# Early modulation pipeline recut into four column-pair steps: w_ada column order, early loads, shift/scale stages and the interleaved v projection

A Trainium2 kernel in raw Bass, reviewed for correctness before it was run.

## The reference

~~~python
import functools
import jax, jax.numpy as jnp
from jax import lax
import numpy as np
D_MODEL = 1024
BATCH = 1
SEQ = 128
DEPTH = 1
DEC_BATCH = 1
DEC_SEQ = 256
PAST_LEN = 128
GRID_W = 64
H_A = 8
DH_A = 64
D_A = H_A * DH_A
WIN_H_MAX = 8
WIN_W = 16
KEY_BLOCK_W = 2 * WIN_W
D_CONV = 512
CONV_W = 3
H_C = 4
DK_C = 128
DV_C = 128
D_CK = H_C * DK_C
D_CV = H_C * DV_C
CHUNK = 16
N_EXPERTS = 64
N_GROUPS = 8
EXPERTS_PER_GROUP = N_EXPERTS // N_GROUPS
TOPK_GROUPS = 4
TOP_K = 8
D_EXPERT = 256
D_SHARED = 256
ROUTED_SCALE = 2.5
N_MOD = 6
EPS = 1e-6
NEG_BIG = -1e30
LOG_FLOOR = 1e-30
SPLIT_SIZES = (D_A, D_A, D_A, D_CONV, D_CONV, D_CONV, D_CK, D_CK, D_CK, D_CV, D_CV, D_MODEL, D_MODEL, D_MODEL)
D_IN = 3 * D_A + 3 * D_CONV + 3 * D_CK + 2 * D_CV + 3 * D_MODEL
kernel_name = 'hybrid_diffusion_na_conv_hgrn2_moe_step'
def rmsnorm(x, g):
    xf = x.astype(jnp.float32)
    y = xf * lax.rsqrt(jnp.mean(xf * xf, axis=-1, keepdims=True) + EPS)
    return (y * g.astype(jnp.float32)).astype(x.dtype)
def lower_bounds(p):
    sm = jax.nn.softmax(p.astype(jnp.float32), axis=0)
    return jnp.cumsum(sm, axis=0) - sm[0:1]
def ctx_attention(q, k, v):
    bsz, t, h, dh = q.shape
    s = jnp.einsum('bqhd,bkhd->bhqk', q, k).astype(jnp.float32) * (dh ** -0.5)
    p = jax.nn.softmax(s, axis=-1).astype(v.dtype)
    return jnp.einsum('bhqk,bkhd->bqhd', p, v).reshape(bsz, t, h * dh)
def na_latent(q, k, v, ck, cv, rpb_l):
    bsz, t, h, dh = q.shape
    rows = t // GRID_W
    kh = min(WIN_H_MAX, rows)
    nbw = GRID_W // WIN_W
    r = np.arange(rows)
    row_idx = np.clip(r - kh // 2, 0, rows - kh)[:, None] + np.arange(kh)[None, :]
    cols = np.arange(GRID_W)
    col_start = np.clip(cols - WIN_W // 2, 0, GRID_W - WIN_W)
    blk_start = np.minimum(col_start[::WIN_W], GRID_W - KEY_BLOCK_W)
    col_idx = blk_start[:, None] + np.arange(KEY_BLOCK_W)[None, :]
    q_cols = cols.reshape(nbw, WIN_W)
    q_start = col_start.reshape(nbw, WIN_W)
    kc = col_idx[:, None, :]
    valid = (kc >= q_start[:, :, None]) & (kc < q_start[:, :, None] + WIN_W)
    dc_idx = np.clip(kc - q_cols[:, :, None] + WIN_W - 1, 0, 2 * WIN_W - 2)
    dr_idx = row_idx - r[:, None] + WIN_H_MAX - 1
    bias = rpb_l[:, dr_idx[:, None, None, :, None], dc_idx[None, :, :, None, :]]
    bias = jnp.where(valid[None, None, :, :, None, :], bias.astype(jnp.float32), NEG_BIG)
    bias = bias.transpose(1, 2, 0, 3, 4, 5).reshape(rows, nbw, h, WIN_W, kh * KEY_BLOCK_W)
    ri = row_idx[:, None, :, None]
    ci = col_idx[None, :, None, :]
    kg = k.reshape(bsz, rows, GRID_W, h, dh)
    vg = v.reshape(bsz, rows, GRID_W, h, dh)
    n_lat = kh * KEY_BLOCK_W
    k_blk = kg[:, ri, ci].reshape(bsz, rows, nbw, n_lat, h, dh)
    v_blk = vg[:, ri, ci].reshape(bsz, rows, nbw, n_lat, h, dh)
    qb = q.reshape(bsz, rows, nbw, WIN_W, h, dh)
    scale = dh ** -0.5
    s_lat = jnp.einsum('brjqhd,brjnhd->brjhqn', qb, k_blk).astype(jnp.float32) * scale + bias
    s_ctx = jnp.einsum('brjqhd,bchd->brjhqc', qb, ck).astype(jnp.float32) * scale
    p = jax.nn.softmax(jnp.concatenate([s_lat, s_ctx], axis=-1), axis=-1).astype(v.dtype)
    o = (jnp.einsum('brjhqn,brjnhd->brjqhd', p[..., :n_lat], v_blk)
         + jnp.einsum('brjhqc,bchd->brjqhd', p[..., n_lat:], cv))
    return o.reshape(bsz, t, h * dh)
def conv_branch(u, gb, gc, w):
    z = gc * u
    zp = jnp.pad(z, ((0, 0), (1, 1), (0, 0)))
    y = w[0] * zp[:, :-2] + w[1] * zp[:, 1:-1] + w[2] * zp[:, 2:]
    return gb * y
def gla_chunk(q, k, v, logf, s0):
    bsz, t, h, dk = q.shape
    dv = v.shape[-1]
    n = t // CHUNK
    def blk(a):
        return a.reshape(bsz, n, CHUNK, h, a.shape[-1]).transpose(0, 3, 1, 2, 4)
    q, k, v, logf = blk(q), blk(k), blk(v), blk(logf)
    b = jnp.cumsum(logf, axis=3)
    causal = np.tril(np.ones((CHUNK, CHUNK), dtype=bool))
    diff = b[:, :, :, :, None, :] - b[:, :, :, None, :, :]
    decay = jnp.exp(jnp.where(causal[:, :, None], diff, NEG_BIG))
    attn = jnp.einsum('bhntd,bhnsd,bhntsd->bhnts', q, k, decay)
    o_intra = jnp.einsum('bhnts,bhnsv->bhntv', attn, v)
    b_last = b[:, :, :, -1:, :]
    kv = jnp.einsum('bhnsd,bhnsv->bhndv', k * jnp.exp(b_last - b), v)
    chunk_decay = jnp.exp(b_last[:, :, :, 0, :])
    def step(s, inp):
        dec, kv_n = inp
        return dec[..., None] * s + kv_n, s
    s_final, s_prev = lax.scan(step, s0, (jnp.moveaxis(chunk_decay, 2, 0), jnp.moveaxis(kv, 2, 0)))
    o_inter = jnp.einsum('bhntd,nbhdv->bhntv', q * jnp.exp(b), s_prev)
    o = (o_intra + o_inter).transpose(0, 2, 3, 1, 4).reshape(bsz, t, h, dv)
    return o, s_final
def hgrn_branch(q, zf, zb, i, og, lb_f, lb_b, norm_g, s0f, s0b):
    bsz, t, _ = q.shape
    f32 = jnp.float32
    qh = q.astype(f32).reshape(bsz, t, H_C, DK_C)
    vh = i.astype(f32).reshape(bsz, t, H_C, DV_C)
    def gates(z, lb):
        z = z.astype(f32).reshape(bsz, t, H_C, DK_C)
        lb = lb.reshape(H_C, DK_C)
        logf = jnp.logaddexp(jnp.log1p(-lb) + jax.nn.log_sigmoid(z), jnp.log(jnp.maximum(lb, LOG_FLOOR)))
        key = (1.0 - lb) * jax.nn.sigmoid(-z)
        return logf, key
    lf_f, k_f = gates(zf, lb_f)
    lf_b, k_b = gates(zb, lb_b)
    o_f, s_f = gla_chunk(qh, k_f, vh, lf_f, s0f)
    rev = lambda a: jnp.flip(a, axis=1)
    o_b, s_b = gla_chunk(rev(qh), rev(k_b), rev(vh), rev(lf_b), s0b)
    o = o_f + rev(o_b)
    o = o * lax.rsqrt(jnp.mean(o * o, axis=-1, keepdims=True) + EPS) * norm_g.astype(f32).reshape(H_C, DV_C)
    o = o.reshape(bsz, t, D_CV) * jax.nn.silu(og.astype(f32))
    return o.astype(q.dtype), s_f, s_b
def moe(x, lp):
    n_tok = x.shape[0]
    s = jax.nn.sigmoid((x @ lp['w_router']).astype(jnp.float32))
    sel = s + lp['b_router'].astype(jnp.float32)
    grp_score = lax.top_k(sel.reshape(n_tok, N_GROUPS, EXPERTS_PER_GROUP), 2)[0].sum(-1)
    _, gidx = lax.top_k(grp_score, TOPK_GROUPS)
    gmask = jax.nn.one_hot(gidx, N_GROUPS, dtype=jnp.float32).sum(-2) > 0
    emask = jnp.repeat(gmask, EXPERTS_PER_GROUP, axis=-1)
    _, eidx = lax.top_k(jnp.where(emask, sel, NEG_BIG), TOP_K)
    w = jnp.take_along_axis(s, eidx, axis=-1)
    w = w / jnp.sum(w, axis=-1, keepdims=True) * ROUTED_SCALE
    combine = jnp.einsum('nk,nke->ne', w, jax.nn.one_hot(eidx, N_EXPERTS, dtype=jnp.float32)).astype(x.dtype)
    hg = jnp.einsum('nd,edf->nef', x, lp['w_gate'])
    hu = jnp.einsum('nd,edf->nef', x, lp['w_up'])
    hid = jax.nn.silu(hg) * hu * combine[:, :, None]
    y = jnp.einsum('nef,efd->nd', hid, lp['w_down'])
    sh = (jax.nn.silu(x @ lp['w_sh_gate']) * (x @ lp['w_sh_up'])) @ lp['w_sh_down']
    return y + sh
def trunk_layer(h, ada, lp, attend, s0f, s0b):
    bsz, t, _ = h.shape
    sh1, sc1, g1, sh2, sc2, g2 = jnp.split(ada, N_MOD, axis=-1)
    n = rmsnorm(h, lp['norm1_g']) * (1 + sc1) + sh1
    split_idx = np.cumsum(SPLIT_SIZES)[:-1].tolist()
    (qa, ka, va, u, gb, gc, qc, zf, zb, ic, oc, ga, gbr, gcr) = jnp.split(n @ lp['w_in'], split_idx, axis=-1)
    heads = lambda a: a.reshape(bsz, t, H_A, DH_A)
    ka, va = heads(ka), heads(va)
    o_a = attend(heads(qa), ka, va)
    o_b = conv_branch(u, gb, gc, lp['w_conv'])
    o_c, s_f, s_b = hgrn_branch(qc, zf, zb, ic, oc, lp['lb_f'], lp['lb_b'], lp['hgrn_g'], s0f, s0b)
    mix = (jax.nn.sigmoid(ga) * (o_a @ lp['w_br_a'])
           + jax.nn.sigmoid(gbr) * (o_b @ lp['w_br_b'])
           + jax.nn.sigmoid(gcr) * (o_c @ lp['w_br_c'])) @ lp['w_out']
    h = h + g1 * mix
    n2 = rmsnorm(h, lp['norm2_g']) * (1 + sc2) + sh2
    y = moe(n2.reshape(bsz * t, D_MODEL), lp).reshape(bsz, t, D_MODEL)
    h = h + g2 * y
    return h, ka, va, s_f, s_b
def setup_inputs(seed: int = 0) -> dict:
    key = jax.random.key(seed)
    ks = jax.random.split(key, 32)
    f32 = jnp.float32
    nrm = lambda kk, shape, sc: jax.random.normal(kk, shape, f32) * sc
    D = D_MODEL
    return {
        'x_prompt': nrm(ks[0], (BATCH, SEQ, D), 1.0),
        'x_sample': nrm(ks[1], (DEC_BATCH, DEC_SEQ, D), 1.0),
        'cache_k': nrm(ks[2], (DEC_BATCH, DEPTH, PAST_LEN, H_A, DH_A), 1.0),
        'cache_v': nrm(ks[3], (DEC_BATCH, DEPTH, PAST_LEN, H_A, DH_A), 1.0),
        'state_hgrn': nrm(ks[4], (DEC_BATCH, DEPTH, 2, H_C, DK_C, DV_C), 0.5),
        'c': nrm(ks[5], (DEC_BATCH, D), 1.0),
        'c_ctx': nrm(ks[6], (D,), 1.0),
        'norm1_g': 1.0 + nrm(ks[7], (DEPTH, D), 0.01),
        'norm2_g': 1.0 + nrm(ks[8], (DEPTH, D), 0.01),
        'w_ada': nrm(ks[9], (DEPTH, D, N_MOD * D), 0.3 * D ** -0.5),
        'b_ada': nrm(ks[10], (DEPTH, N_MOD * D), 0.01),
        'w_in': nrm(ks[11], (DEPTH, D, D_IN), D ** -0.5),
        'rpb': nrm(ks[12], (DEPTH, H_A, 2 * WIN_H_MAX - 1, 2 * WIN_W - 1), 0.1),
        'w_conv': nrm(ks[13], (DEPTH, CONV_W, D_CONV), CONV_W ** -0.5),
        'lb_fwd': nrm(ks[14], (DEPTH, D_CK), 0.1),
        'lb_bwd': nrm(ks[15], (DEPTH, D_CK), 0.1),
        'hgrn_norm_g': 1.0 + nrm(ks[16], (DEPTH, D_CV), 0.01),
        'w_br_a': nrm(ks[17], (DEPTH, D_A, D), D_A ** -0.5),
        'w_br_b': nrm(ks[18], (DEPTH, D_CONV, D), D_CONV ** -0.5),
        'w_br_c': nrm(ks[19], (DEPTH, D_CV, D), D_CV ** -0.5),
        'w_out': nrm(ks[20], (DEPTH, D, D), D ** -0.5),
        'w_router': nrm(ks[21], (DEPTH, D, N_EXPERTS), D ** -0.5),
        'b_router': nrm(ks[22], (DEPTH, N_EXPERTS), 0.01),
        'w_gate': nrm(ks[23], (DEPTH, N_EXPERTS, D, D_EXPERT), D ** -0.5),
        'w_up': nrm(ks[24], (DEPTH, N_EXPERTS, D, D_EXPERT), D ** -0.5),
        'w_down': nrm(ks[25], (DEPTH, N_EXPERTS, D_EXPERT, D), D_EXPERT ** -0.5),
        'w_sh_gate': nrm(ks[26], (DEPTH, D, D_SHARED), D ** -0.5),
        'w_sh_up': nrm(ks[27], (DEPTH, D, D_SHARED), D ** -0.5),
        'w_sh_down': nrm(ks[28], (DEPTH, D_SHARED, D), D_SHARED ** -0.5),
        'final_norm_g': 1.0 + nrm(ks[29], (D,), 0.01),
    }
def reference(x_prompt, x_sample, cache_k, cache_v, state_hgrn, c, c_ctx, norm1_g, norm2_g, w_ada, b_ada,
              w_in, rpb, w_conv, lb_fwd, lb_bwd, hgrn_norm_g, w_br_a, w_br_b, w_br_c, w_out, w_router,
              b_router, w_gate, w_up, w_down, w_sh_gate, w_sh_up, w_sh_down, final_norm_g):
    f32 = jnp.float32
    lbs_f = lower_bounds(lb_fwd)
    lbs_b = lower_bounds(lb_bwd)
    def layer_params(l):
        return {'norm1_g': norm1_g[l], 'norm2_g': norm2_g[l], 'w_in': w_in[l], 'w_conv': w_conv[l],
                'lb_f': lbs_f[l], 'lb_b': lbs_b[l], 'hgrn_g': hgrn_norm_g[l],
                'w_br_a': w_br_a[l], 'w_br_b': w_br_b[l], 'w_br_c': w_br_c[l], 'w_out': w_out[l],
                'w_router': w_router[l], 'b_router': b_router[l], 'w_gate': w_gate[l], 'w_up': w_up[l],
                'w_down': w_down[l], 'w_sh_gate': w_sh_gate[l], 'w_sh_up': w_sh_up[l], 'w_sh_down': w_sh_down[l]}
    h = x_prompt
    zero_state = jnp.zeros((x_prompt.shape[0], H_C, DK_C, DV_C), f32)
    ks_list, vs_list, st_list = [], [], []
    for l in range(DEPTH):
        ada = jax.nn.silu(c_ctx) @ w_ada[l] + b_ada[l]
        h, k_l, v_l, s_f, s_b = trunk_layer(h, ada, layer_params(l), ctx_attention, zero_state, zero_state)
        ks_list.append(k_l)
        vs_list.append(v_l)
        st_list.append(jnp.stack([s_f, s_b], axis=1))
    y_prompt = rmsnorm(h, final_norm_g)
    new_cache_k = jnp.stack(ks_list, axis=1)
    new_cache_v = jnp.stack(vs_list, axis=1)
    new_state_hgrn = jnp.stack(st_list, axis=1)
    g = x_sample
    for l in range(DEPTH):
        ada = (jax.nn.silu(c) @ w_ada[l] + b_ada[l])[:, None, :]
        attend = functools.partial(na_latent, ck=cache_k[:, l], cv=cache_v[:, l], rpb_l=rpb[l])
        g, _, _, _, _ = trunk_layer(g, ada, layer_params(l), attend,
                                    state_hgrn[:, l, 0].astype(f32), state_hgrn[:, l, 1].astype(f32))
    y_sample = rmsnorm(g, final_norm_g)
    return (y_prompt, y_sample, new_cache_k, new_cache_v, new_state_hgrn)
_drawn_inputs = setup_inputs
def setup_inputs(seed=0):
    import zlib
    import numpy as np
    out = dict(_drawn_inputs(seed))
    spreads = {}
    factors = {'cache_k': 3.963,
     'cache_v': 10.663,
     'state_hgrn': 30.156,
     'norm1_g': 5.281,
     'norm2_g': 14.317,
     'b_ada': 2.895,
     'rpb': 49.465,
     'hgrn_norm_g': 39.192,
     'final_norm_g': 34.444}
    for name, (base, spread) in spreads.items():
        noise = np.random.default_rng([zlib.crc32(name.encode()), seed]).standard_normal(out[name].shape)
        drawn = base * np.exp(spread * noise) if base else spread * noise
        out[name] = __import__('jax').numpy.asarray(drawn.astype(out[name].dtype))
    for name, factor in factors.items():
        out[name] = (out[name] * factor).astype(out[name].dtype)
    return out
~~~

## The kernel before

This version passed the check below.

Parts that the change does not touch are left out, as marked.

~~~python
from contextlib import ExitStack
import numpy as np
import concourse.bass as bass
from concourse import mybir
F32 = mybir.dt.float32
F32R = mybir.dt.float32r
I32 = mybir.dt.int32
U32 = mybir.dt.uint32
ALU = mybir.AluOpType
ACT = mybir.ActivationFunctionType
AX = mybir.AxisListType
P = 128
D = 1024
KD = D // P
NT = 3
T = NT * P
CTX = P
GRID_W = 64
NH, DH = 8, 64
HC = 4
WCH = 512
NE, TOPK, NG, TOPG = 64, 8, 8, 4
DE = 256
ROUTED_SCALE = 2.5
EPS = 1e-6
NEG_BIG = -1e30
LOG_FLOOR = 1e-30
LEVELS = (2, 4, 8, 16, 32, 64, 128)
LATE = ([("src", 1)] + [("br", i) for i in range(4)] + [("src", 2)] + [("br", i) for i in range(4, 8)])
LATE_LOW_AT = {4: [("src", 1), ("br", 0)], 5: [("br", 1)], 6: [("br", 2)], 7: [("br", 3)], 9: [("src", 2)],
               10: [("br", 4)], 12: [("br", 5)], 14: [("br", 6)], 16: [("br", 7)]}
CG = 32
HALF = P // 2
BIG0 = NE
RTAB = P
RPAD = RTAB + 8
UNITS_MAX = NE // 2 * 3
BODY = 12
PASSES = UNITS_MAX // BODY
BR_EARLY = 7
HO_BANK = (6, 4, 5)
SH_BANK = (4, 5, 0)
WS, XGS, AHEAD, GAHEAD = 4, 3, 4, 3
NOWHERE = 4096
TAIL_BANK = (0, 2, 6)
PT_BANK = (4, 6, 7)
K_ID, K_SEL, K_MASK, K_LEV, K_SCAN, K_TRI, K_ONE, K_R128, K_TOK, K_COL, K_T8, K_END, K_SUB = range(13)
K_W = [P, 2 * P, GRID_W, 7 * P, T, P, P, P, NT * 4, 2, NG * NG, 0, RTAB]
K_AT = [sum(K_W[:i]) for i in range(14)]
C_N1, C_N2, C_C, C_ADA, C_LB, C_CONV, C_HG = range(7)
C_W = [KD, KD, 2 * KD, 4 * KD, 2 * HC, 12, HC]
C_AT = [sum(C_W[:i]) for i in range(8)]
def shape_constants():
# ... lines 54 to 63 left out
    put(K_SCAN, np.tile((np.arange(T) % P != 0).astype(np.float32), (P, 1)))
# ... lines 65 to 68 left out
    put(K_R128, np.tile(p[None, :].astype(np.float32), (P, 1)))
# ... lines 70 to 74 left out
    put(K_SUB, np.tile(np.where(r < BIG0, r % 2 * HALF - 1, -1 - P * (r - BIG0))[None].astype(np.float32), (P, 1)))
    g = np.arange(NG)
    put(K_T8, np.tile((g[None, :] < g[:, None]).astype(np.float32).reshape(1, -1), (P, 1)))
    return k
IN_CHUNKS = ["v", "ic", "q", "k", "u", "gb", "gc", "qc", "zf", "zb", "oc"] + [f"g{n}" for n in range(6)]
TOK_CHUNKS = ("v", "ic")
ADA_IN = {name: 4 + n for n, name in enumerate(("qc", "zf", "zb", "oc", "g0", "g1", "g2", "g3"))}
ADA_PLACE = {c: n for n, c in enumerate((4, 5, 10, 11, 6, 7, 8, 9))}
EARLY = 4
STREAM = ([x for n, name in enumerate(IN_CHUNKS)
# ... lines 85 to 88 left out
SLOT_OF = {key: n for n, key in enumerate(STREAM)}
ISSUE = list(range(len(STREAM)))
# ... lines 91 to 93 left out
NSLOT = 3
SPLIT = ("q", "k", "u", "gb", "gc", "qc", "zf", "zb", "oc")
def projection_units():
# ... lines 97 to 99 left out
    for c, name in enumerate(IN_CHUNKS):
        for j in range(NT if name in TOK_CHUNKS else 4):
            units.append((name, c, j))
            if j == 2 and name in ADA_IN:
                units.append(("ada", ADA_IN[name], 0))
    return units
UNITS = projection_units()
AFTER = {}
for _n, (_name, _c, _j) in enumerate(UNITS):
    AFTER[("ada", _c) if _name == "ada" else _name] = _n + 1
FOUR_BANKS = AFTER["zf"]
SPLIT_G = [n for n, (name, c, j) in enumerate(UNITS) if name[0] == "g" and name[1].isdigit()]
def unit_stages(n):
    name, c, j = UNITS[n]
    s = [("unit", n)]
    if n + 1 == AFTER["v"]:
        s.append(("n_low",))
    if n + 3 == AFTER["oc"]:
        s.append(("n_move",))
    if n + 2 == AFTER["oc"]:
        s += [("split_g", SPLIT_G[0]), ("split_g", SPLIT_G[1])]
    if n in SPLIT_G[:-2]:
        s.append(("split_g", SPLIT_G[SPLIT_G.index(n) + 2]))
    nxt = IN_CHUNKS[c + 1] if name != "ada" and c + 1 < len(IN_CHUNKS) else None
    if nxt in SPLIT:
        if name in TOK_CHUNKS and j < 2:
            s.append(("split", nxt, j))
        elif name not in TOK_CHUNKS and j % 2:
            s.append(("split", nxt, j // 2))
    return s
def schedule():
    s = [("csilu",), ("norm1",), ("unit", 0), ("xt", 0), ("modt", 0), ("unit", 1), ("xt", 1), ("modt", 1), ("mods", 0)]
    for k in range(KD):
        s.append(("vk", k))
        if k in (1, 2):
            s.append(("unit", k + 1))
        if k == 3:
            s += [("modt", 2), ("modt", 3), ("mods", 1), ("ic_split",), ("n_high",)]
    att = s_heads = 0
    fill = []
    for n, (name, c, j) in enumerate(UNITS):
        if n < EARLY:
            continue
        if n + 1 > AFTER["zb"]:
            if name == "ada":
                fill[-1] += unit_stages(n)
            else:
                fill.append(unit_stages(n))
            continue
        s += unit_stages(n)
        if n + 1 > AFTER["k"] and att <= NH and j % 2 == 0 and name != "ada":
            if att > 0:
                s.append(("probs_t", att - 1))
            if att < NH:
                s.append(("scores", att))
            att += 1
        elif att > 0 and j % 2 == 1 and name != "ada" and s_heads < att - 1:
            s.append(("values", s_heads))
            s_heads += 1
        if name == "zf":
            s.append(("conv", j))
        if n + 1 == AFTER["k"]:
            s.append(("cache",))
    stages = [(("gates",), 3), (("decays",), 1), (("sums",), 3), (("ops", 0), 1)]
    for i in range(16):
# ... lines 165 to 184 left out
SCHEDULE = schedule()
assert SLOT_OF["sh", 0] % NSLOT == 0
assert [x for x in SCHEDULE if x[0] == "values"][-1][1] == NH - 1
def trunk(nc, x, consts, cols, b_gate, w_ada, w_in, w_br, w_out, rpb, cache_k, cache_v, state, w_router, b_router,
          w_sh_gate, w_sh_up, w_sh_down, w_gate, w_up, w_down, final_g, y, new_k, new_v, new_state):
    ada_rows = nc.dram_tensor("ada_rows", (P // CG, 2, 8 * WCH), F32, kind="Internal").ap()
    gate_rows = nc.dram_tensor("gate_rows", (4 * D,), F32, kind="Internal").ap()
    n2_rows = nc.dram_tensor("n2_rows", (T, D), F32, kind="Internal").ap()
    y_parts = nc.dram_tensor("y_parts", (T * TOPK, D), F32, kind="Internal").ap()
    with ExitStack() as ctx:
        def sb(name, shape, dt=F32):
            return ctx.enter_context(nc.sbuf_tensor(name, shape, dt))
        def sem(name):
            return ctx.enter_context(nc.semaphore(name))
        PS = ctx.enter_context(nc.psum_tensor("PS", [P, 8, 512], F32))
        K = sb("K", [P, K_AT[K_END]])
        C = sb("C", [P, C_AT[7]])
# ... lines 202 to 207 left out
        def with_rounded(name, shape, n):
            with nc.sbuf_tensor(name + "_r", [P, n], F32R) as r:
# ... lines 210 to 219 left out
        ring = bigA[:, :].rearrange("p (s n) -> p s n", s=NSLOT)
        def cut(t, at, shape, names="abcd"):
            n = int(np.prod(shape))
            v = t[:, at:at + n]
# ... lines 224 to 227 left out
        G = cut(bigB, 0, (24, T))
        X = cut(bigB, 0, (NT, D))
        XN = cut(bigB, 3072, (NT, D))
        ADA = bigB[:, 6144:8192]
        EARLY_W = [bigB[:, 9216:13312], bigB[:, 13312:17408], bigB[:, 17408:21504], bigD[:, 0:4096]]
        pair = sel[:, :, 0]
        NHI = cut(bigB_r, 0, (KD, T))
        NLO = cut(nT_r, 0, (KD, T))
        WHI = cut(bigB_r, 3072, (2, KD, 256))
        WLO = cut(bigA_r, 0, (NSLOT, KD, 512))
        NHI2 = cut(bigC_r, 0, (KD, T))
        GHI = [cut(bigC_r, 3072, (KD, P)), cut(bigB_r, 12288, (KD, P))]
        ICH = cut(bigB_r, 13824, (KD, WCH))
        CK = bigB[:, 8192:8704]
        CKO = bigB[:, 8704:9216]
        ATT = 9216
        Q = cut(bigB, ATT, (4, T))
        KT = cut(bigB, ATT + 1536, (4, T))
        V = cut(bigB, ATT + 3072, (NT, 512))
        E = cut(bigB, ATT, (2, 768))
        QX = bigB[:, ATT + 1536:ATT + 2304]
        KX = bigB[:, ATT + 2304:ATT + 3072]
        KH = cut(bigB, ATT, (4, HC, P))
        KHT = cut(bigB, ATT + 2048, (4, HC, P))
        ST2 = cut(bigB, ATT, (2, HC, P))
        XH = cut(bigB, ATT, (NT, D))
        T1 = OQ = bigB[:, ATT + 3072:ATT + 3584]
        FG = bigB[:, ATT + 3584:ATT + 4608]
        UU = cut(bigB, 13824, (4, T))
        AT_ = cut(bigB, 13824, (HC, NT, P))
        OCT = UU
        GB = cut(bigB, 15360, (4, T))
        GC = cut(bigB, 16896, (4, 388))
        ZP = cut(bigB, 18448, (4, 388))
        KEY = cut(bigB, 16896, (2, HC, T))
        QC = cut(bigB, 20000, (HC, T))
        Z = cut(bigB, 21536, (2, HC, T))
        ADA_T = [bigB[:, 7168:7680], bigB[:, 7680:8192]]
        BIAS = cut(bigC, 0, (2, 2, T))
        CV = bigC[:, 1536:2048]
        CKT = cut(bigC, 2048, (4, P))
        SB = cut(bigC, 2560, (3, T))
        PR = cut(bigC, 3712, (3, T))
        PT = cut(bigC, 4864, (3, 2 * P))
        PTC = bigC[:, 5632:5760]
        EB = Z[:, :, :, CTX:T]
        STC = cut(bigC, 2048, (2, HC, P))
        OS = [bigC[:, 3072 + 512 * m:3584 + 512 * m] for m in range(NT)]
        MODP = cut(bigC, 5632, (2, 4, 2 * KD))
        ST = cut(bigC, 4608, (2, HC, P))
        GBC = cut(bigC, 0, (2, 2, D))
        csil_flat = csil[:, :, :].rearrange("p k c -> p (k c)")
        GRC = cut(csil_flat, 0, (8, 16))
        BGC = csil_flat[:, 128:144]
        SRC_H = [None, cut(nT_r, 0, (4, T)), cut(nT_r, 4 * T, (4, T))]
        SRC_L = [None, cut(bigB_r, 15360, (4, T)), cut(bigB_r, 13824, (4, T))]
        BRH = [cut(bigB_r, 16896 + 1024 * i, (4, 2 * P)) for i in range(7)] + [cut(bigB_r, 15360, (4, 2 * P))]
        IC = cut(bigD, 0, (NT, 512))
        OG = cut(bigD, 1536, (HC, T))
        OA = cut(bigD, 3072, (4, T))
        WSLOT = [bigB[:, 0:6144], bigA[:, 6144:12288], bigA[:, 0:6144], bigB[:, 13824:19968]]
        GU_W = [w[:, 0:4096].rearrange("p (g k n) -> p g k n", g=2, k=KD) for w in WSLOT]
        DN_W = [w[:, 4096:6144].rearrange("p (k n) -> p k n", k=2) for w in WSLOT]
# ... lines 291 to 293 left out
        XG = [bigB[:, 19968:20992], bigB[:, 20992:22016], nT_flat[:, 0:D]]
        HID = cut(bigB, 8192, (2, DE))
        HT = cut(bigB, 8704, (2, 2, P))
        HTH = cut(bigB_r, 8704, (2, 2, P))
        HTL = cut(bigB_r, 12288, (2, 2, P))
        DNH = cut(bigC_r, 0, (2, D))
        DNL = [cut(bigB_r, 4096, (2, D)), cut(bigA_r, 10240, (2, D))]
        SHO = [bigC[:, 0:D], bigC[:, D:2 * D], nT_flat[:, 2 * D:3 * D]]
        XT = cut(bigB, 6144, (2, KD, P))
        YS = cut(bigB, 22016, (2, D))
        HS = cut(bigB, 24064, (2, DE))
        WR = cut(bigD, 0, (KD, NE))
        BR = bigD[:, 512:576]
        SG = cut(bigD, 576, (NT, NE))
        SE = cut(bigD, 768, (NT, NE))
        SM = cut(bigD, 960, (NT, NE))
        MK = cut(bigD, 1152, (NT, NE))
        WW = cut(bigD, 1344, (NT, NE))
        M8 = cut(bigD, 1536, (NT, NG, 8))
        GB8 = cut(bigD, 1728, (NT, 8))
        CNT, BIG, END, STA, EON, TMP = (bigD[:, 2112 + 64 * i:2176 + 64 * i] for i in range(6))
        NSM, NBG, STS, STB, RC = (bigD[:, 1536 + 64 * i:1600 + 64 * i] for i in range(5))
        RK = cut(bigD, 1856, (NT, NE))
        TE = cut(bigC, 4864, (7, P))
        TER = cut(bigD, 3808, (NT, P))
        TAB = cut(bigD_r, 2496, (NT, RPAD, 3))
        POSR = cut(bigC, 4864, (NT, RPAD))
        GS = cut(bigD, 4160, (NT, NG))
        GK = cut(bigD, 4184, (NT, NG))
        T8 = cut(bigD, 4208, (NT, 8))
        WSUM = bigD[:, 4232:4235]
        SUBC = bigD[:, 4280:4280 + RTAB]
        RHS = cut(bigD_r, 4408, (2, 2, NT, 4))
        OH = cut(bigC_r, 4096, (2, NT, P))
        WC = bigD[:, 4260:4260 + BODY]
        NCNT = bigD[:, 4272:4273]
        IDX = sb("IDX", [P, BODY, 2], I32)
        ROW = sb("ROW", [1, RTAB + 4], I32)
        YG = ([cut(bigA, i, (2, D)) for i in (0, 2048, 6144, 8192)]
              + [cut(bigB, i, (2, D)) for i in (0, 2048, 6144, 13824, 15872, 19968)]
              + [cut(nT_flat, D, (2, D)), cut(bigD, 0, (2, D))])
        OHT = cut(bigC, 0, (2, NT, P))
        ACC = bigC[:, D:2 * D]
        TOKF = small[:, 92:94]
        SHG = cut(bigA, 0, (KD, 2 * DE))
        SHD = cut(bigA, 4096, (2, D))
        YN = XH
# ... lines 341 to 503 left out
        def half_of(name, half):
            c = IN_CHUNKS.index(name)
            w = slot(("in", c)).rearrange("p (k n) -> p k n", k=KD)
            cols = slice(half * 256, (half + 1) * 256)
            return w[:, :, cols], WLO[:, SLOT_OF["in", c] % NSLOT, :, cols], 2 * SPLIT.index(name) + half
        def gate_unit(n):
            _, c, j = UNITS[n]
            w = slot(("in", c)).rearrange("p (k n) -> p k n", k=KD)
            cols = slice(j * P, (j + 1) * P)
            return w[:, :, cols], WLO[:, SLOT_OF["in", c] % NSLOT, :, cols], SPLIT_G.index(n)
        def unit_count(eng):
# ... lines 515 to 517 left out
        def _(sp):
            sp.dma_start(C[:], cols).then_inc(in_cols, 16)
            wi = w_in.rearrange("(p k) n -> p k n", k=KD)
            wa = w_ada.rearrange("(p k) n -> p k n", k=KD)
            order = {n: i for i, n in enumerate(["q", "k", "v", "u", "gb", "gc", "qc", "zf", "zb", "ic", "oc"])}
            sp.dma_start(K[:, 0:K_AT[K_LEV]], consts[:, 0:K_AT[K_LEV]]).then_inc(in_x, 16)
            for n in ISSUE:
                src, i = STREAM[n]
                if n < 2:
                    for c in (2 * n, 2 * n + 1):
                        sp.dma_start(EARLY_W[c].rearrange("p (k n) -> p k n", k=KD),
                                     wa[:, :, c * WCH:(c + 1) * WCH]).then_inc(early_ada[c], 16)
                if n == NSLOT:
                    sp.dma_start(K[:, K_AT[K_LEV]:K_AT[K_END]], consts[:, K_AT[K_LEV]:K_AT[K_END]]).then_inc(in_small, 16)
                    sp.dma_start(CK, cache_k).then_inc(in_cache, 16)
                    sp.dma_start(CV, cache_v).then_inc(in_cache, 16)
                before = STREAM[n - NSLOT] if n >= NSLOT else ("", 0)
                if n >= NSLOT:
                    free_after(sp, before)
                dst = ring[:, n % NSLOT, :]
                if src == "ada":
                    a = wa[:, :, i * WCH:(i + 1) * WCH]
                    sp.dma_start(dst.rearrange("p (k n) -> p k n", k=KD), a).then_inc(loaded[n % NSLOT], 16)
                elif src == "in":
                    i = order.get(IN_CHUNKS[i], i)
                    a = wi[:, :, i * WCH:(i + 1) * WCH]
                    sp.dma_start(dst.rearrange("p (k n) -> p k n", k=KD), a).then_inc(loaded[n % NSLOT], 16)
                elif src == "br":
                    a = w_br[i].rearrange("(k p) n -> p k n", p=P)
                    sp.dma_start(dst.rearrange("p (k n) -> p k n", k=4), a).then_inc(loaded[n % NSLOT], 16)
                elif src == "out":
                    if i == 0:
# ... lines 550 to 553 left out
                        sp.dma_start(SUBC, consts[:, K_AT[K_SUB]:K_AT[K_SUB] + RTAB]).then_inc(fin_loaded, 16)
                    a = w_out.rearrange("(k p) n -> p k n", p=P)[:, :, i * WCH:(i + 1) * WCH]
                    sp.dma_start(dst.rearrange("p (k n) -> p k n", k=KD), a).then_inc(loaded[n % NSLOT], 16)
                elif src == "sh":
# ... lines 558 to 569 left out
                if before[0] == "ada" and before[1] >= 4:
# ... lines 571 to 573 left out
                    for g in range(P // CG):
                        sp.dma_start(ada_rows[g, :, at:at + WCH], ADA_T[c % 2][CG * g:CG * g + 2, :]).then_inc(ada_out[c % 2], 16)
            wg = w_gate.rearrange("e (p k) n -> e p (k n)", k=KD)
            wu = w_up.rearrange("e (p k) n -> e p (k n)", k=KD)
# ... lines 578 to 628 left out
        def _(act):
# ... lines 630 to 635 left out
            for ev in SCHEDULE:
                st = ev[0]
                if st == "csilu":
                    act.wait_ge(in_cols, 16)
                    act.wait_ge(zeroed, 1)
                    nc.scalar.activation(csil[:, :, 0:2].rearrange("p k v -> p v k"),
                                         cc(C_C).rearrange("p (v k) -> p v k", v=2), ACT.Silu).then_inc(csil_ready, 1)
                elif st == "norm1":
                    act.wait_ge(in_x, 32)
# ... lines 645 to 649 left out
                elif st == "xt":
                    for k in range(4 * ev[1], 4 * ev[1] + 4):
                        act.wait_ge(xnt_ready, k + 1)
                        nc.scalar.activation(nT[:, k, :], PS[:, 2 + k % 4, 0:T], ACT.Copy).then_inc(xt_copied, 1)
                elif st == "unit":
                    n = ev[1]
# ... lines 656 to 809 left out
                elif st == "late_act":
                    b = ev[1]
                    if b == 0:
                        act.wait_ge(ho_ready, NT)
                        act.wait_ge(ada_out[0], 256)
                        act.wait_ge(ada_out[1], 256)
                        act.dma_start(GRC, ada_rows[:, :, 0:4 * WCH].rearrange("g v (p c) -> p (g v) c", c=16)).then_inc(ada_back, 16)
                        for i in range(2):
                            cols = ada_rows[:, :, (4 + 2 * i) * WCH:(6 + 2 * i) * WCH].rearrange("g v (p k) -> p (g v) k", k=KD)
                            act.dma_start(MODP[:, i, :, :].rearrange("p g (v k) -> p (g v) k", v=2), cols).then_inc(ada_back, 16)
                        act.dma_start(XH, x.rearrange("(m p) d -> p m d", p=P)).then_inc(in_xh, 16)
                        act.dma_start(BGC, b_gate[0].rearrange("(p c) -> p c", c=16)).then_inc(bg_loaded, 16)
# ... lines 822 to 854 left out
                    act.wait_ge(wo_taken, 2 * m + 2)
                    nc.scalar.activation(XN2[:, m, :], XH[:, m, :], ACT.Square,
                                         accum_out=small[:, m:m + 1]).then_inc(ssq2, 1)
                    act.wait_ge(ms2, m + 1)
                    nc.scalar.activation(small[:, 8 + m:9 + m], small[:, 4 + m:5 + m], ACT.Sqrt).then_inc(root2, 1)
                    if m == NT - 1:
                        nc.scalar.activation(small[:, 84:85], small[:, 83:84], ACT.Sigmoid)
                elif st == "norm_t" and ev[1] == NT - 1:
                    m = ev[1]
                    act.wait_ge(mod_ready, 3)
                    act.wait_ge(n2_ready, m)
                    act.wait_ge(xnt2, 2 * m + 2)
                    for k in range(4, KD):
                        nc.scalar.activation(nT[:, k, m * P:(m + 1) * P], PS[:, 1, k % 4 * P:(k % 4 + 1) * P], ACT.Identity,
                                             bias=modc[:, 2, 1, k:k + 1], scale=modc[:, 3, 1, k:k + 1]).then_inc(xt_copied, 1)
                elif st == "rows":
                    m = ev[1]
                    for hf in range(2):
                        act.wait_ge(n2t_ready, 2 * m + hf + 1)
# ... lines 874 to 1007 left out
        def _(dve):
# ... lines 1009 to 1019 left out
            def one_hots(turn2, s, b):
                halves = [(0, P, BIG0 + s)] if s < 2 else [(0, HALF, 0), (HALF, P, 1)]
                for h, (lo, hi, at) in enumerate(halves):
                    place = POSR[:, :, bass.ds(turn2 + at, 1)].broadcast_to([P, NT, hi - lo])
                    slots = kc(K_R128)[:, lo:hi].unsqueeze(1).broadcast_to([P, NT, hi - lo])
                    nc.vector.tensor_tensor(OH[:, b, :, lo:hi], slots, place, ALU.is_equal)
                    ins = nc.vector.tensor_copy(RHS[:, b, h, :, 1:4],
                                                TAB[:, :, bass.ds(turn2 + at, 1), :].rearrange("p m o c -> p m (o c)").bitcast(F32))
                ins.then_inc(oh_done, 1)
            def take_index(u, p, s):
                dve.wait_ge(ix_ready, u + 1)
                for h, (lo, hi) in enumerate([(0, P)] if s < 2 else [(0, HALF), (HALF, P)]):
                    ix = PS[lo:hi, 4, 4 * h:4 * h + 4]
                    nc.vector.tensor_reduce(WC[lo:hi, p:p + 1], ix[:, 2:4], AX.X, ALU.add)
                    ins = nc.vector.tensor_scalar(IDX[lo:hi, p, :], ix[:, 0:2], float(NOWHERE), None, ALU.add)
                ins.then_inc(idx_done, 1)
            def modulate(k0):
                for k in range(k0, k0 + 4):
                    dve.wait_ge(xt_copied, k + 1)
                    for v, toks in enumerate((slice(0, CTX), slice(CTX, T))):
                        ins = nc.vector.tensor_scalar(nT[:, k, toks], nT[:, k, toks], modc[:, 1, v, k:k + 1],
                                                      modc[:, 0, v, k:k + 1], ALU.mult, ALU.add)
                        if v == 0:
                            ins.then_inc(dve_order, 1)
                            chain[0] += 1
                        else:
                            ins.then_inc(n_ready, 1)
                if k0 > 0:
                    dve.wait_ge(n_ready, KD)
                    dve.wait_ge(dve_order, chain[0])
            def mod_columns(which, ks, norm, cnt, src):
                n = ks.stop - ks.start
                b = cc(C_ADA).rearrange("p (s k) -> p s k", s=4)
                for s in range(2):
                    link(nc.vector.tensor_tensor(modc[:, which + s, :, ks], src[:, s, :, ks],
                                                 b[:, which + s, ks].unsqueeze(1).broadcast_to([P, 2, n]), ALU.add))
                link(nc.vector.tensor_scalar(modc[:, which + 1, :, ks], modc[:, which + 1, :, ks], 1.0, None, ALU.add))
                nc.vector.tensor_tensor(modc[:, which + 1, :, ks], modc[:, which + 1, :, ks],
                                        norm[:, ks].unsqueeze(1).broadcast_to([P, 2, n]), ALU.mult).then_inc(mod_ready, 1)
                dve.wait_ge(mod_ready, cnt)
            def take_level(i):
                dve.wait_ge(lev_ready, i + 1)
# ... lines 1062 to 1086 left out
            for ev in SCHEDULE:
                st = ev[0]
                if st == "norm1":
                    dve.wait_ge(ssq_done, NT)
                    nc.vector.tensor_scalar(small[:, 4:4 + NT], small[:, 0:NT], 1.0 / D, EPS, ALU.mult, ALU.add).then_inc(ssq_of, 1)
# ... lines 1092 to 1094 left out
                    for m in range(NT):
                        nc.vector.tensor_scalar(XN[:, m, :], X[:, m, :], small[:, 12 + m:13 + m], None, ALU.mult).then_inc(xn_ready, 1)
                elif st == "ic_split":
                    dve.wait_ge(nhi_done, 1)
                    nc.vector.tensor_tensor(WLO[:, SLOT_OF["in", 1] % NSLOT, :, :],
# ... lines 1100 to 1106 left out
                elif st == "split_g":
                    lows.append(ev[1])
                    if SPLIT_G.index(ev[1]) == 2 or SPLIT_G.index(ev[1]) > 20:
                        low_part()
                elif st == "split":
                    w, low, i = half_of(*ev[1:])
                    dve.wait_ge(whi_done, i + 1)
                    nc.vector.tensor_tensor(low, w, WHI[:, i % 2, :, :].bitcast(F32), ALU.subtract).then_inc(wlo_done, 1)
                elif st == "mods":
                    hf = ev[1]
                    dve.wait_ge(in_cols, 16)
                    dve.wait_ge(modt_ready, hf + 1)
                    mod_columns(0, slice(4 * hf, 4 * hf + 4), cc(C_N1), hf + 1,
                                PS[:, 7, 0:32].rearrange("p (s k v) -> p s v k", s=2, v=2))
                    modulate(4 * hf)
                elif st == "scores":
                    h = ev[1]
                    for u in range(3):
                        i = 3 * h + u
                        dve.wait_ge(s_ready, i + 1)
                        if h > 0:
                            dve.wait_ge(exp_ready, 3 * h)
                        if u < 2:
                            dve.wait_ge(bias_masked, 2 * h + 2)
# ... lines 1131 to 1136 left out
                        nc.vector.tensor_reduce(small[:, 16 + u:17 + u], SB[:, u, 0:w], AX.X, ALU.max,
                                                negate=True).then_inc(max_ready, 1)
                    for u in range(3):
                        i = 3 * h + u
# ... lines 1141 to 1195 left out
                elif st == "ops":
# ... lines 1197 to 1204 left out
                    if l < 7:
                        L = LEVELS[l]
# ... lines 1207 to 1314 left out
                            dve.wait_ge(br_taken, i + 1)
                            nc.vector.tensor_tensor(G[:, j, :], G[:, j, :], g, ALU.add).then_inc(mix_done, 1)
                            if br == 1 and j == KD - 1:
                                dve.wait_ge(mix_done, KD)
                        late_lows(i)
                elif st == "mod2":
                    dve.wait_ge(ada_back, 48)
                    link(nc.vector.tensor_tensor(MODP[:, :, 0:2, :], MODP[:, :, 0:2, :], MODP[:, :, 2:4, :], ALU.add))
                    link(nc.vector.tensor_tensor(MODP[:, :, 0, :], MODP[:, :, 0, :], MODP[:, :, 1, :], ALU.add))
                    mod_columns(2, slice(0, KD), cc(C_N2), 3, MODP[:, :, 0, :].rearrange("p s (v k) -> p s v k", v=2))
                elif st == "wout":
                    m = ev[1]
                    hf = ev[2]
                    s = slice(hf * 512, (hf + 1) * 512)
                    dve.wait_ge(in_xh, 16)
                    dve.wait_ge(gate_out, 48)
                    dve.wait_ge(wo_ready, 2 * m + hf + 1)
                    link(nc.vector.tensor_tensor(T1, PS[:, 6 + hf, :], GBC[:, 0, min(m, 1), s], ALU.mult))
                    nc.vector.tensor_tensor(XH[:, m, s], XH[:, m, s], T1, ALU.add).then_inc(wo_taken, 1)
# ... lines 1334 to 1488 left out
            def rows_of(m, chunks):
                for n, c in enumerate(chunks):
                    i = 4 * m + c
                    dve.wait_ge(y_back[i], 32 if i < EARLY else 16)
                    if n == 0:
                        link(nc.vector.tensor_tensor(ACC, YG[i][:, 0, :], YG[i][:, 1, :], ALU.add))
# ... lines 1495 to 1528 left out
        def _(pe):
# ... lines 1530 to 1542 left out
            for ev in SCHEDULE:
# ... lines 1544 to 1546 left out
                elif st == "unit":
# ... lines 1548 to 1553 left out
                    elif n >= 2:
                        pe.wait_ge(unit_taken, EARLY if n in (AFTER["v"], AFTER["v"] + 1) else n - 1)
                    if n == FOUR_BANKS:
                        pe.wait_ge(s_taken, 3 * NH)
# ... lines 1558 to 1570 left out
                    else:
# ... lines 1572 to 1600 left out
                        elif tok:
                            cols, low, out = slice(j * P, (j + 1) * P), WLO[:, SLOT_OF["in", c] % NSLOT, :, :], PS[:, bank, :]
                            pe.wait_ge(nhi_done, 2)
                            pe.wait_ge(nlo_done, 1)
# ... lines 1605 to 1607 left out
                            for k in range(KD):
                                if j == 0:
                                    pe.wait_ge(nlo_done, k + 2)
                                last = mm(out, NLO[:, k, cols], ICH[:, k, :], start=False, stop=(k == KD - 1))
                            last.then_inc(unit_ready, 1)
                        else:
                            product(PS[:, bank, 0:T], lambda k: w[:, k, j * P:(j + 1) * P], lambda k: nT[:, k, :], KD).then_inc(unit_ready, 1)
                elif st == "modt":
                    c = ev[1]
                    hf, s_ = c // 2, c % 2
                    pe.wait_ge(unit_taken, c + 1)
                    pe.wait_ge(in_x, 32)
                    for k in range(4 * hf, 4 * hf + 4):
                        at = c * WCH + k % 4 * P
                        last = mm(PS[:, 7, (s_ * KD + k) * 2:(s_ * KD + k) * 2 + 2], ADA[:, at:at + P], pair, start=True, stop=True)
                    if s_ == 1:
                        last.then_inc(modt_ready, 1)
                elif st == "vk":
                    k = ev[1]
                    if k == 0:
                        arrived(pe, ("in", 0))
                        pe.wait_ge(xt_copied, KD)
                    pe.wait_ge(n_ready, k + 1)
                    w = slot(("in", 0)).rearrange("p (k n) -> p k n", k=KD)
                    for j in range(NT):
                        ins = mm(PS[:, bank_of(EARLY + j), :], nT[:, k, j * P:(j + 1) * P], w[:, k, :], start=(k == 0), stop=(k == KD - 1))
                        if k == KD - 1:
                            ins.then_inc(unit_ready, 1)
                elif st == "xt":
                    if ev[1] == 0:
                        pe.wait_ge(xn_ready, NT)
                    for k in range(4 * ev[1], 4 * ev[1] + 4):
                        if k >= 4:
                            pe.wait_ge(xt_copied, k - 3)
                        for m in range(NT):
                            last = nc.tensor.transpose(PS[:, 2 + k % 4, m * P:(m + 1) * P], XN[:, m, k:D:KD], ident)
# ... lines 1644 to 1653 left out
                elif st == "scores":
# ... lines 1655 to 1658 left out
                    for u in range(3):
# ... lines 1660 to 1663 left out
                        if u < 2:
                            q = Q[o:o + DH, j, CTX + u * P:CTX + (u + 1) * P]
                            mm(PS[:, bank, 0:2 * P], q, KT[o:o + DH, j, CTX:T], start=True, stop=True)
                            mm(PS[:, bank, 2 * P:3 * P], q, CKT[o:o + DH, j, :], start=True, stop=True).then_inc(s_ready, 1)
                        else:
                            mm(PS[:, bank, 0:P], Q[o:o + DH, j, 0:CTX], KT[o:o + DH, j, 0:CTX], start=True, stop=True).then_inc(s_ready, 1)
                elif st == "probs_t":
                    h = ev[1]
# ... lines 1672 to 1680 left out
                elif st == "values":
# ... lines 1682 to 1687 left out
                    product(PS[o:o + DH, 5, 0:2 * P], lambda k: vs[k], lambda k: PT[:, k, :], 3)
                    mm(PS[o:o + DH, 5, 2 * P:3 * P], V[:, 0, h * DH:(h + 1) * DH], PTC, start=True, stop=True).then_inc(pv_ready, 1)
                elif st == "level":
                    i = ev[1]
# ... lines 1692 to 1801 left out
                elif st == "route":
# ... lines 1803 to 1807 left out
                    for k in range(KD):
                        if m == NT - 1:
                            if k < 4:
                                pe.wait_ge(n2_ready, NT + k)
                            else:
                                pe.wait_ge(xt_copied, KD + k - 3)
                        last = mm(PS[:, 6, m * NE:(m + 1) * NE], nT[:, k, m * P:(m + 1) * P], WR[:, k, :], start=(k == 0), stop=(k == KD - 1))
                    last.then_inc(rt_ready, 1)
# ... lines 1816 to 1821 left out
                elif st == "row":
                    pe.wait_ge(tab_ready, 1)
                    mm(PS[0:1, 1, 0:RTAB], NCNT, ident, start=True, stop=True)
                    mm(PS[0:1, 1, RTAB:2 * RTAB], RC[:, 0:1], ident, start=True, stop=True).then_inc(pr_ready, 1)
                elif st == "table_t":
                    pe.wait_ge(n2_rowed, 2 * NT)
# ... lines 1828 to 1942 left out
            with pe.Fori(0, PASSES) as pas:
                with pe.If(pas * BODY + 1 <= units):
                    for p in range(BODY):
                        i = pas * BODY + (1 + p)
                        with pe.If(i <= units):
                            step(i, p)
            def loaded_rows(m, c, first, stop):
                i = 4 * m + c
                pe.wait_ge(y_back[i], 32 if i < EARLY else 16)
                for r in range(2):
                    for hf in range(2):
                        last = mm(PS[:, TAIL_BANK[m] + hf, :], ident, YG[i][:, r, hf * 512:(hf + 1) * 512],
                                  start=(first and r == 0), stop=(stop and r == 1))
                return last
            def kept_rows(m, first, stop):
                for b in range(2):
                    for hf in range(2):
                        last = mm(PS[:, TAIL_BANK[m] + hf, :], OHT[:, b, m, :], YS[:, b, hf * 512:(hf + 1) * 512],
                                  start=(first and b == 0), stop=(stop and b == 1))
                return last
            loaded_rows(0, 0, True, False)
            pe.wait_ge(oht_done, 1)
            kept_rows(0, False, True).then_inc(part_ready, 1)
            kept_rows(1, True, False)
            loaded_rows(1, 0, False, False)
            loaded_rows(1, 1, False, True).then_inc(part_ready, 1)
            kept_rows(2, True, False)
            loaded_rows(2, 0, False, False)
            loaded_rows(2, 1, False, True).then_inc(part_ready, 1)
_OUTS = [("y", (T, D)), ("new_k", (P, 512)), ("new_v", (P, 512)), ("new_state", (2, HC, P, P))]
def kernel(**inputs):
    import concourse.bacc as _bacc
    from concourse.bass_utils import run_bass_kernel_spmd as _run
    a = {k: np.ascontiguousarray(v) for k, v in inputs.items()}
    pk = lambda v: v.reshape(P, KD)
    hp = lambda v: v.reshape(-1, P).T
    b_ada = a["b_ada"][0].reshape(6, D)
    cols = np.concatenate(
        [pk(a["norm1_g"][0]), pk(a["norm2_g"][0]), pk(a["c_ctx"]), pk(a["c"][0])]
        + [pk(b_ada[i]) for i in (0, 1, 3, 4)]
        + [hp(a["lb_fwd"][0]), hp(a["lb_bwd"][0]), hp(a["w_conv"][0]), hp(a["hgrn_norm_g"][0])], 1)
    w_ada = a["w_ada"][0]
    first = w_ada[:, 0:2 * D].reshape(D, 2, P, 2, 4).transpose(0, 3, 1, 4, 2).reshape(D, 2 * D)
    w_ada = np.concatenate([first, w_ada[:, 2 * D:]], 1)
    arrays = {
        "x": np.concatenate([a["x_prompt"][0], a["x_sample"][0]], 0),
        "consts": shape_constants(),
        "cols": cols,
        "b_gate": np.tile(np.concatenate([b_ada[2], b_ada[5]])[None], (2, 1)),
        "w_ada": w_ada,
        "w_in": a["w_in"][0],
        "w_br": np.concatenate([a["w_br_a"], a["w_br_b"], a["w_br_c"]], 0),
        "w_out": a["w_out"][0],
        "rpb": a["rpb"][0],
        "cache_k": a["cache_k"].reshape(P, 512),
        "cache_v": a["cache_v"].reshape(P, 512),
        "state": a["state_hgrn"][0, 0],
        "w_router": a["w_router"][0],
# ... lines 2001 to 2011 left out
    args = [nc.dram_tensor(f"in_{k}", v.shape, mybir.dt.from_np(v.dtype), kind="ExternalInput").ap() for k, v in arrays.items()]
    outs = [nc.dram_tensor(f"out_{k}", shape, F32, kind="ExternalOutput").ap() for k, shape in _OUTS]
# ... lines 2014 to 2020 left out
~~~

## The change

The first four w_ada chunks are re-permuted so that each one carries both shift and scale for two of the eight column groups. Normalised activations can then be modulated two groups at a time, as soon as one chunk has arrived. The v projection starts after the first chunk and advances two k steps per chunk, where it used to wait for two chunks. The input DMA order and the semaphore totals are adjusted to match.

~~~diff
--- before.py
+++ after.py
@@ -127,15 +127,19 @@
         elif name not in TOK_CHUNKS and j % 2:
             s.append(("split", nxt, j // 2))
     return s
 def schedule():
-    s = [("csilu",), ("norm1",), ("unit", 0), ("xt", 0), ("modt", 0), ("unit", 1), ("xt", 1), ("modt", 1), ("mods", 0)]
-    for k in range(KD):
-        s.append(("vk", k))
-        if k in (1, 2):
-            s.append(("unit", k + 1))
-        if k == 3:
-            s += [("modt", 2), ("modt", 3), ("mods", 1), ("ic_split",), ("n_high",)]
+    s = [("csilu",), ("norm1",)]
+    for c in range(EARLY):
+        s.append(("unit", c))
+        if c == 0:
+            s.append(("xt", 0))
+        s += [("modt", c), ("mods", c)]
+        if c == 0:
+            s.append(("xt", 1))
+        if c == EARLY - 1:
+            s += [("ic_split",), ("n_high",)]
+        s += [("vk", 2 * c), ("vk", 2 * c + 1)]
     att = s_heads = 0
     fill = []
     for n, (name, c, j) in enumerate(UNITS):
         if n < EARLY:
@@ -523,9 +527,9 @@
             sp.dma_start(K[:, 0:K_AT[K_LEV]], consts[:, 0:K_AT[K_LEV]]).then_inc(in_x, 16)
             for n in ISSUE:
                 src, i = STREAM[n]
                 if n < 2:
-                    for c in (2 * n, 2 * n + 1):
+                    for c in (0,) if n == 0 else (1, 2, 3):
                         sp.dma_start(EARLY_W[c].rearrange("p (k n) -> p k n", k=KD),
                                      wa[:, :, c * WCH:(c + 1) * WCH]).then_inc(early_ada[c], 16)
                 if n == NSLOT:
                     sp.dma_start(K[:, K_AT[K_LEV]:K_AT[K_END]], consts[:, K_AT[K_LEV]:K_AT[K_END]]).then_inc(in_small, 16)
@@ -860,9 +864,9 @@
                     if m == NT - 1:
                         nc.scalar.activation(small[:, 84:85], small[:, 83:84], ACT.Sigmoid)
                 elif st == "norm_t" and ev[1] == NT - 1:
                     m = ev[1]
-                    act.wait_ge(mod_ready, 3)
+                    act.wait_ge(mod_ready, EARLY + 1)
                     act.wait_ge(n2_ready, m)
                     act.wait_ge(xnt2, 2 * m + 2)
                     for k in range(4, KD):
                         nc.scalar.activation(nT[:, k, m * P:(m + 1) * P], PS[:, 1, k % 4 * P:(k % 4 + 1) * P], ACT.Identity,
@@ -1033,9 +1037,9 @@
                     nc.vector.tensor_reduce(WC[lo:hi, p:p + 1], ix[:, 2:4], AX.X, ALU.add)
                     ins = nc.vector.tensor_scalar(IDX[lo:hi, p, :], ix[:, 0:2], float(NOWHERE), None, ALU.add)
                 ins.then_inc(idx_done, 1)
             def modulate(k0):
-                for k in range(k0, k0 + 4):
+                for k in range(k0, k0 + 2):
                     dve.wait_ge(xt_copied, k + 1)
                     for v, toks in enumerate((slice(0, CTX), slice(CTX, T))):
                         ins = nc.vector.tensor_scalar(nT[:, k, toks], nT[:, k, toks], modc[:, 1, v, k:k + 1],
                                                       modc[:, 0, v, k:k + 1], ALU.mult, ALU.add)
@@ -1043,9 +1047,9 @@
                             ins.then_inc(dve_order, 1)
                             chain[0] += 1
                         else:
                             ins.then_inc(n_ready, 1)
-                if k0 > 0:
+                if k0 + 2 == KD:
                     dve.wait_ge(n_ready, KD)
                     dve.wait_ge(dve_order, chain[0])
             def mod_columns(which, ks, norm, cnt, src):
                 n = ks.stop - ks.start
@@ -1112,14 +1116,14 @@
                     w, low, i = half_of(*ev[1:])
                     dve.wait_ge(whi_done, i + 1)
                     nc.vector.tensor_tensor(low, w, WHI[:, i % 2, :, :].bitcast(F32), ALU.subtract).then_inc(wlo_done, 1)
                 elif st == "mods":
-                    hf = ev[1]
+                    c = ev[1]
                     dve.wait_ge(in_cols, 16)
-                    dve.wait_ge(modt_ready, hf + 1)
-                    mod_columns(0, slice(4 * hf, 4 * hf + 4), cc(C_N1), hf + 1,
+                    dve.wait_ge(modt_ready, c + 1)
+                    mod_columns(0, slice(2 * c, 2 * c + 2), cc(C_N1), c + 1,
                                 PS[:, 7, 0:32].rearrange("p (s k v) -> p s v k", s=2, v=2))
-                    modulate(4 * hf)
+                    modulate(2 * c)
                 elif st == "scores":
                     h = ev[1]
                     for u in range(3):
                         i = 3 * h + u
@@ -1320,9 +1324,9 @@
                 elif st == "mod2":
                     dve.wait_ge(ada_back, 48)
                     link(nc.vector.tensor_tensor(MODP[:, :, 0:2, :], MODP[:, :, 0:2, :], MODP[:, :, 2:4, :], ALU.add))
                     link(nc.vector.tensor_tensor(MODP[:, :, 0, :], MODP[:, :, 0, :], MODP[:, :, 1, :], ALU.add))
-                    mod_columns(2, slice(0, KD), cc(C_N2), 3, MODP[:, :, 0, :].rearrange("p s (v k) -> p s v k", v=2))
+                    mod_columns(2, slice(0, KD), cc(C_N2), EARLY + 1, MODP[:, :, 0, :].rearrange("p s (v k) -> p s v k", v=2))
                 elif st == "wout":
                     m = ev[1]
                     hf = ev[2]
                     s = slice(hf * 512, (hf + 1) * 512)
@@ -1613,21 +1617,19 @@
                         else:
                             product(PS[:, bank, 0:T], lambda k: w[:, k, j * P:(j + 1) * P], lambda k: nT[:, k, :], KD).then_inc(unit_ready, 1)
                 elif st == "modt":
                     c = ev[1]
-                    hf, s_ = c // 2, c % 2
                     pe.wait_ge(unit_taken, c + 1)
                     pe.wait_ge(in_x, 32)
-                    for k in range(4 * hf, 4 * hf + 4):
-                        at = c * WCH + k % 4 * P
-                        last = mm(PS[:, 7, (s_ * KD + k) * 2:(s_ * KD + k) * 2 + 2], ADA[:, at:at + P], pair, start=True, stop=True)
-                    if s_ == 1:
-                        last.then_inc(modt_ready, 1)
+                    for s_ in range(2):
+                        for k in (2 * c, 2 * c + 1):
+                            at = c * WCH + (2 * s_ + k % 2) * P
+                            last = mm(PS[:, 7, (s_ * KD + k) * 2:(s_ * KD + k) * 2 + 2], ADA[:, at:at + P], pair, start=True, stop=True)
+                    last.then_inc(modt_ready, 1)
                 elif st == "vk":
                     k = ev[1]
                     if k == 0:
                         arrived(pe, ("in", 0))
-                        pe.wait_ge(xt_copied, KD)
                     pe.wait_ge(n_ready, k + 1)
                     w = slot(("in", 0)).rearrange("p (k n) -> p k n", k=KD)
                     for j in range(NT):
                         ins = mm(PS[:, bank_of(EARLY + j), :], nT[:, k, j * P:(j + 1) * P], w[:, k, :], start=(k == 0), stop=(k == KD - 1))
@@ -1981,9 +1983,9 @@
         [pk(a["norm1_g"][0]), pk(a["norm2_g"][0]), pk(a["c_ctx"]), pk(a["c"][0])]
         + [pk(b_ada[i]) for i in (0, 1, 3, 4)]
         + [hp(a["lb_fwd"][0]), hp(a["lb_bwd"][0]), hp(a["w_conv"][0]), hp(a["hgrn_norm_g"][0])], 1)
     w_ada = a["w_ada"][0]
-    first = w_ada[:, 0:2 * D].reshape(D, 2, P, 2, 4).transpose(0, 3, 1, 4, 2).reshape(D, 2 * D)
+    first = w_ada[:, 0:2 * D].reshape(D, 2, P, EARLY, 2).transpose(0, 3, 1, 4, 2).reshape(D, 2 * D)
     w_ada = np.concatenate([first, w_ada[:, 2 * D:]], 1)
     arrays = {
         "x": np.concatenate([a["x_prompt"][0], a["x_sample"][0]], 0),
         "consts": shape_constants(),
~~~

## The check

The check is the build for the chip, then a run in the instruction-level simulator with its race detector on. The run must end, and the outputs must be finite and agree with the reference within bounds. The ways it can end:

A. it passes
B. a data race: two accesses to the same memory (SBUF, PSUM or DRAM) that nothing orders, a PSUM bank conflict among them
C. a semaphore race: a wait that different increments can meet, or an increment or clear that is not ordered with a wait and can change what the wait sees
D. deadlock or hang: instructions wait on each other for ever, whether the build finds the cycle, the simulator stops, or the run times out
E. NaN or inf turns up in an output or on the way
F. wrong values: finite, but they differ from the reference by more than the check allows
G. a read of memory that was never written or still holds another tile's data, or an access out of bounds
H. the build refuses the kernel: no space, an operand or instruction that the hardware rules do not allow, or a check of the builder such as low-precision accumulation
I. the chip stops the program with an error

## The review, before the run

**Column layout.** `reshape(D, 2, P, EARLY, 2).transpose(0, 3, 1, 4, 2)` orders columns as (c, s, k%2, p). Chunk c therefore holds shift and scale for k = 2c and 2c+1. `at = c * WCH + (2 * s_ + k % 2) * P` reads exactly that, and the destination column `(s_ * KD + k) * 2` is unchanged. Safe.

**Counts.**
- `modt_ready` now rises once per chunk, and `mods` waits for c+1.
- `mod_ready` reaches 4 after the early steps and 5 after `mod2`. Both visible later users were moved to `EARLY + 1`.
- `n_ready` still rises once per k, to 8.
- `unit_ready` order is still units 0 to 3, then three increments at k = 7.

**PSUM bank 7.** `modt` c+1 writes the bank that `mods` c reads. On PE, `vk` 2c+1 comes first and waits `n_ready` 2c+2. DVE raises that only after `mod_columns` has read the bank and waited on `mod_ready`. Ordered. Each modt product is a single start/stop matmul, so clearing written-bits loses nothing.

**Deadlock.** PE runs unit 0, xt 0, modt 0, xt 1, vk 0, vk 1, unit 1, modt 1 and so on. ACT needs only `xnt_ready` for its copies. DVE needs `modt_ready` and `xt_copied`. SP issues early chunk 0, then the v weights, then chunks 1 to 3. No cycle found.

**SBUF.** ADA (6144–8192) is clear of XN (3072–6144). `ic_split` and `n_high` still follow the last modulation, and `nT[:, k]` is read by PE only after `n_ready` k+1. In the visible code these are safe.

**PSUM banks of the v accumulation.** This is the least trusted place. The change deletes `pe.wait_ge(xt_copied, KD)` from `vk` 0, leaving only the weight arrival and `pe.wait_ge(n_ready, k + 1)`.

`xt` puts its transposes in `PS[:, 2 + k % 4, ...]`, so k = 4..7 refill banks 2, 3, 4 and 5. ACT empties them with `nc.scalar.activation(nT[:, k, :], PS[:, 2 + k % 4, 0:T], ACT.Copy)`.

`vk` 0 opens three full accumulators, `PS[:, bank_of(EARLY + j), :]`. The body of `bank_of` is not shown, but the banks can be counted:
- modt owns bank 7.
- The ada units need at least one bank that v does not use, because units 1 to 3 are issued while the v sums are open. The `n >= 2` wait on `n - 1` points to two.
- Outside banks 2 to 5, that leaves at most two banks, probably one, for three accumulators.

At least one v accumulator therefore lies in a bank that xt 1 has just filled. The deleted wait is what protected it.

The remaining waits do not replace it:
- `n_ready` 1 comes from `modulate(0)` at k = 0, which waited only `xt_copied` 1.
- xt 1 on PE waits `xt_copied` k-3, at most 4 at k = 7.
- So when PE reaches `vk` 0 it knows of four copies. Copies 5 to 8, which read the second filling, are unordered with the new matmul writes.
- `vk` 1 adds only `xt_copied` 2. The first v step that implies all eight copies is `vk` 2, which comes after `modt` 1's wait for `unit_taken` 2, raised by ACT behind its eight copies.

In the old version the wait for 8 closed this whatever the schedule was. Here a `start=True` matmul may overwrite transposed activations before ACT has read them. ACT reading while PE writes is also a same-bank access, which the Trainium skill's page "PSUM — Partial Sum Buffer" says is neither arbitrated nor stalled. Slow arrival of the v weights may hide the overlap in time, but a DMA arrival does not order PE against ACT. The race detector should report PE's write against ACT's read.

If timing did let the write win, nT for some k in 4..7 would be corrupt and values would be wrong. The race report should come before that.

**Chances.** A 8%, B 84%, C 2%, D 2%, E 0.5%, F 2%, G 1%, H 0.3%, I 0.2%.

Forecast: B

## The result

The version failed with a data race.

~~~text
PsumBankConflict: PSUM bank conflict (core 0): PE WRITE(PS) and the earlier Activation READ(PS) both use PSUM bank 4, partitions 0-31, and nothing orders them: the earlier instruction is Activation instruction #14 and engine PE is only synchronized with Activation instructions through #11. Two engines may not access one 2048-byte PSUM bank within the same 32-partition quadrant at the same time, reads included and whether or not their bytes overlap (here partitions 0-127 on Activation and 0-127 on PE): the bank is one single-ported RAM per partition and the hardware does not arbitrate. On trn2 the NEFF runs to completion and NRT reports TRAINIUM_NC_ERROR_TYPE_PSUM_COLLISION (NRT_EXEC_COMPLETED_WITH_ERR, code 1004), a colliding read can return corrupted data and a colliding Activation or DVE write is mostly dropped; measured for every pairing of a PE write, an Activation read or write and a DVE read or write in one block, clean across quadrants and across banks. Order the two with a semaphore wait, or put them on different banks. (neuron-cc's scheduler fences such pairs, in a pass concourse does not run; Tile serializes the accesses to each PSUM bank.)
Prior Instruction I-1250 : ACT Activation wait:S[normed_transposed]>=7 out=[dt.float32@nT_set+2304:[[3072, 128], [1, 384]]] in=[dt.float32@PS_set+2048:[[4096, 128], [1, 384]], 0, 1, 0] func=ActivationFunctionType.Copy  update:S[normed_transposed_copied_then_modulated_2]++1
Current Instruction I-5118 :  PE Matmult wait:S[modulated]>=1 out=[dt.float32@PS_set+2048:[[4096, 128], [1, 512]]] in=[dt.float32@bigA_set:[[12288, 128], [1, 512]], dt.float32@nT_set:[[3072, 128], [1, 128]]] start_tensor_calc=True stop_tensor_calc=False tile_size=(128, 128) tile_position=(0, 0) 
~~~

## The repair

A later version passed the same check. Against the failing version:

~~~diff
--- before.py
+++ after.py
@@ -1623,18 +1623,19 @@
                     for s_ in range(2):
                         for k in (2 * c, 2 * c + 1):
                             at = c * WCH + (2 * s_ + k % 2) * P
                             last = mm(PS[:, 7, (s_ * KD + k) * 2:(s_ * KD + k) * 2 + 2], ADA[:, at:at + P], pair, start=True, stop=True)
                     last.then_inc(modt_ready, 1)
                 elif st == "vk":
                     k = ev[1]
                     if k == 0:
                         arrived(pe, ("in", 0))
+                        pe.wait_ge(xt_copied, KD)
                     pe.wait_ge(n_ready, k + 1)
                     w = slot(("in", 0)).rearrange("p (k n) -> p k n", k=KD)
                     for j in range(NT):
                         ins = mm(PS[:, bank_of(EARLY + j), :], nT[:, k, j * P:(j + 1) * P], w[:, k, :], start=(k == 0), stop=(k == KD - 1))
                         if k == KD - 1:
                             ins.then_inc(unit_ready, 1)
                 elif st == "xt":
                     if ev[1] == 0:
                         pe.wait_ge(xn_ready, NT)
~~~

## Why

The fault is one deleted line. In `vk`, under `if k == 0`, the change removed `pe.wait_ge(xt_copied, KD)`. What remains before the first v matmul is the weight arrival and `pe.wait_ge(n_ready, k + 1)`, which is a wait for 1.

The two instructions in the message can be placed by their offsets.

- **The read.** The Activation copy writes `nT_set+2304`. A row of nT per k is 384 columns, and 2304 / 384 = 6, so this is `nc.scalar.activation(nT[:, k, :], PS[:, 2 + k % 4, 0:T], ACT.Copy)` at k = 6. Its bank is 2 + 6 % 4 = 4, which agrees with `PS_set+2048` (2048 / 512 = 4). Its wait of 7 is `xnt_ready, k + 1`.
- **The write.** The matmul waits on `S[modulated]>=1`, has start set and stop clear, reads `nT_set` from offset 0 and writes 512 columns at `PS_set+2048`. That is `vk` 0 with j = 0, so its accumulator is bank 4.

The missing order can be counted.

- `xt` 1 on PE waits `xt_copied` k - 3. The largest is 4, at k = 7, so PE knows of the copies for k = 0 to 3.
- `n_ready` 1 comes from `modulate(0)` at k = 0, which waited for `xt_copied` 1 only. It adds nothing.
- The copy at k = 6 makes the seventh increment, so nothing orders PE after it.

The tool says the same: the read is Activation instruction #14 and PE is synchronized through #11. In the schedule, only `modt` and `mods` stand between the two `xt` stages. If the four later copies follow the first four directly on that engine, #11 is the copy at k = 3, three before #14.

For the nT data alone, `n_ready` is enough: a modulated row has already been copied. The deleted wait had a second duty. It told PE that the banks holding the second filling of transposes had been emptied before v sums were opened in them.

The repair puts `pe.wait_ge(xt_copied, KD)` back in `vk` 0 and changes nothing else. With eight copies done, every read of the transpose banks has finished before any v accumulator is written. This is a real ordering, so it cures the race rather than silencing the check. It adds no cycle: the copies need only `xnt_ready`, and the transposes that raise it stand before `vk` 0 in PE's order. That version passed.

The rest of the change stays in the passing version: the new column order of `w_ada`, the two-group `modt`, `mods` and `modulate`, the counts of `EARLY + 1`, and the order of the early loads. None of it had to change for the version to pass.

The evidence does not settle which banks the j = 1 and j = 2 accumulators use, nor whether they would have been reported too. The tool calls the read the earlier one, so in this run it came first for this pair. Whether any value would have come out wrong is not run.

## On a chip

It can do harm: the two accesses share bank 4 on all partitions and also overlap in bytes, and the Trainium skill's page "PSUM — Partial Sum Buffer" says that two such accesses at the same time are not arbitrated, raise a collision error and mostly give the reader wrong data. If the write landed before the copy, nT would hold v sums in place of transposed activations. Whether the two meet in time depends, among other things, on when the v weights arrive relative to the first ada chunk, and no chip run is shown.

## The review in hindsight

The review was right in letter and cause. The deciding step was to ask what a deleted wait had protected besides the data it seems to name, and then to bound what PE still knew: "xt 1 on PE waits `xt_copied` k-3, at most 4 at k = 7". That matches the tool's "only synchronized with Activation instructions through #11", if the copies are consecutive.

The body of `bank_of` was not printed, so the review counted banks to show that some v accumulator must share one with the second set of transposes. The run gave bank 4 for j = 0. It also declined to accept the weight DMA's arrival as an order between PE and ACT, which held.

No real flaw shows in the steps that carried the forecast.

## What to carry to other kernels

When a change drops a wait because a later semaphore already covers the data, list every buffer the old wait also released, PSUM banks included. Count what the engine still knows from its remaining waits, and compare it with the last access, read or write, that another engine makes to each bank it is about to write. When stages are cut finer so that a consumer starts earlier, check the banks reused by work that still runs beside it, since a count that is enough for one row may say nothing of the others.

